# A change to a kernel

A Trainium2 kernel in raw Bass. Each change is traced through the code before it is run; then its result is given, and at the end why.

## The inputs

From the reference program:

~~~python
D_MODEL = 1024
BATCH = 1
SEQ = 128
DEPTH = 1
DEC_BATCH = 1
DEC_SEQ = 512
PAST_LEN = 128
GRID_W = 64
N_HEADS = 4
DM = 2 * D_MODEL
DV = DM // N_HEADS
DQK = DV // 2
N_FGROUPS = 4
DF = D_MODEL
DG = DF // N_FGROUPS
D_FF = ((8 * D_MODEL // 3 + 255) // 256) * 256
CHUNK = 64
N_GATES = 4 * N_HEADS
ALPHA = (2 * DEPTH) ** 0.25
BETA = (8 * DEPTH) ** -0.25
LN_EPS = 1e-5
Q_END = N_HEADS * DQK
K_END = Q_END + N_HEADS * DQK
V_END = K_END + DM
O_END = V_END + DM
G_END = O_END + N_GATES
F_END = G_END + DF
GA_END = F_END + D_MODEL
N_IN = GA_END + D_MODEL
SPLITS = [Q_END, K_END, V_END, O_END, G_END, F_END, GA_END]
kernel_name = 'hybrid_mlstm_fnet_diffusion_step'
_drawn_inputs = setup_inputs
def setup_inputs(seed: int = 0) -> dict:
    key = jax.random.key(seed)
    ks = jax.random.split(key, 20)
    def nrm(k, shape, scale):
        return jax.random.normal(k, shape, jnp.float32) * scale
    x_prompt = nrm(ks[0], (BATCH, SEQ, D_MODEL), 1.0)
    x_sample = nrm(ks[1], (DEC_BATCH, DEC_SEQ, D_MODEL), 1.0)
    c = nrm(ks[2], (DEC_BATCH, D_MODEL), 1.0)
    state_C = nrm(ks[3], (DEC_BATCH, DEPTH, 2, N_HEADS, DV, DQK), 0.1)
    state_n = nrm(ks[4], (DEC_BATCH, DEPTH, 2, N_HEADS, DQK), 0.1)
    state_m = jax.random.uniform(ks[5], (DEC_BATCH, DEPTH, 2, N_HEADS), jnp.float32, 0.0, 2.0)
    c_ctx = nrm(ks[6], (D_MODEL,), 1.0)
    w_mod = nrm(ks[7], (DEPTH, D_MODEL, 6 * D_MODEL), D_MODEL ** -0.5)
    b_mod = nrm(ks[8], (DEPTH, 6 * D_MODEL), 0.02)
    w_in = nrm(ks[9], (DEPTH, D_MODEL, N_IN), D_MODEL ** -0.5)
    gate_base = jnp.array([0.0, 3.0], jnp.float32).reshape(1, 1, 2, 1)
    b_gate = (gate_base + nrm(ks[10], (DEPTH, 2, 2, N_HEADS), 0.1)).reshape(DEPTH, N_GATES)
    mh_gain = 1.0 + nrm(ks[11], (DEPTH, DM), 0.02)
    w_branch_a = nrm(ks[12], (DEPTH, DM, D_MODEL), DM ** -0.5)
    w_branch_b = nrm(ks[13], (DEPTH, DF, D_MODEL), DF ** -0.5)
    w_out = nrm(ks[14], (DEPTH, D_MODEL, D_MODEL), BETA * D_MODEL ** -0.5)
    ln_gain = 1.0 + nrm(ks[15], (DEPTH, 2, D_MODEL), 0.02)
    ln_bias = nrm(ks[16], (DEPTH, 2, D_MODEL), 0.02)
    w_ffn_in = nrm(ks[17], (DEPTH, D_MODEL, 2 * D_FF), D_MODEL ** -0.5)
    w_ffn_out = nrm(ks[18], (DEPTH, D_FF, D_MODEL), BETA * D_FF ** -0.5)
    return {'x_prompt': x_prompt, 'x_sample': x_sample, 'c': c,
            'state_C': state_C, 'state_n': state_n, 'state_m': state_m,
            'c_ctx': c_ctx, 'w_mod': w_mod, 'b_mod': b_mod, 'w_in': w_in, 'b_gate': b_gate,
            'mh_gain': mh_gain, 'w_branch_a': w_branch_a, 'w_branch_b': w_branch_b, 'w_out': w_out,
            'ln_gain': ln_gain, 'ln_bias': ln_bias, 'w_ffn_in': w_ffn_in, 'w_ffn_out': w_ffn_out}
def setup_inputs(seed=0):
    import zlib
    import numpy as np
    out = dict(_drawn_inputs(seed))
    spreads = {}
    factors = {'state_C': 5.045, 'state_n': 8.0, 'state_m': 8.0, 'mh_gain': 8.0}
    for name, (base, spread) in spreads.items():
        noise = np.random.default_rng([zlib.crc32(name.encode()), seed]).standard_normal(out[name].shape)
        drawn = base * np.exp(spread * noise) if base else spread * noise
        out[name] = __import__('jax').numpy.asarray(drawn.astype(out[name].dtype))
    for name, factor in factors.items():
        out[name] = (out[name] * factor).astype(out[name].dtype)
    return out
~~~

## The kernel

This version passes the check below. Parts that the changes do not touch are left out, as marked.

~~~python
from contextlib import ExitStack
import numpy as np
import concourse.bass as bass
from concourse import mybir
F32 = mybir.dt.float32
F32R = mybir.dt.float32r
I32 = mybir.dt.int32
ALU = mybir.AluOpType
ACT = mybir.ActivationFunctionType
P = 128
DMODEL = 1024
NC = 128
NL = 512
NT = NC + NL
TT = NT // P
LT = NL // P
GRID_W = 64
H = 4
DM = 2 * DMODEL
DV = DM // H
DQK = DV // 2
KD = DMODEL // P
KQ = DQK // P
KV = DV // P
NG = 4
DG = DMODEL // NG
CUT = 256
XW = DG + 2
DFF = ((8 * DMODEL // 3 + 255) // 256) * 256
KF = DFF // P
ALPHA = float(np.float32(2.0 ** 0.25))
EPS = 1e-5
QSCALE = DQK ** -0.5
UB = 8
UW = UB * P
FB = KF // 2
FW = FB * P
U_PASS1 = 0
U_B = 2 * NG
U_GA = U_B + 2 * KD
U_HEAD = U_GA + KD
HU = 2 * KQ + 4 + KV
U_MIX = U_HEAD + H * HU
U_OUT = U_MIX + 2 * KD
U_FF1 = U_OUT + KD
U_FF2 = U_FF1 + 2 * KF
U_END = U_FF2 + 2 * KD
NMOD = 6 * KD
MOD1 = 2 * KD
A_F = 0
A_B = A_F + 2 * NG
A_GA = A_B + KD
A_HEAD = A_GA + KD // 2
HA = 7
A_MIX = A_HEAD + HA * H
A_OUT = A_MIX + KD // 2
A_XT = A_OUT + KD // 2
A_FF1 = A_XT + KD // 2
A_FF2 = A_FF1 + KF
MAGIC = float(0x5F3759DF)
def build(nc, wunits, wffo, wmod, xT, cT, bmod, consts, dft_c, dft_l, dft_x, wgate, gate_bias,
# ... lines 62 to 64 left out
    with ctx:
        sem = lambda name: ctx.enter_context(nc.semaphore(name))
        psum = ctx.enter_context(nc.psum_tensor("psum", [P, 8, 512], F32))
        flat = psum[:, :, :].rearrange("p b c -> p (b c)")
        z_dram = nc.dram_tensor("z_dram", [KD, P, NT], F32, kind="Internal").ap()
        ga_dram = nc.dram_tensor("ga_dram", [KD, P, NT], F32, kind="Internal").ap()
        yg_dram = nc.dram_tensor("yg_dram", [H, KV, P, NT], F32, kind="Internal").ap()
        x1_dram = nc.dram_tensor("x1_dram", [KD, P, NT], F32, kind="Internal").ap()
        top = [(nc.sbuf_base + 63) // 64 * 64]
        def at(name, shape, dt, cursor):
            t = nc.alloc_sbuf_tensor_at(name, shape, dt, offset=cursor[0])
            size = int(np.prod(shape[1:])) * 4
            cursor[0] += (size + 63) // 64 * 64
            assert cursor[0] <= nc.sbuf_usable_end, (name, cursor[0])
            return t
# ... lines 80 to 90 left out
        em_t = keep("em_t", [P, TT, 4, 32])
# ... lines 92 to 95 left out
        m0b = keep("m0b", [P, 2, H])
# ... lines 97 to 111 left out
        wg = keep("wg", [P, 2])
# ... lines 113 to 163 left out
        ch = [h_end]
# ... lines 165 to 171 left out
        v_lo = at("v_lo", [P, TT, DV], F32R, ch)
        og = at("og", [P, KV, NT], F32, ch)
        r_sb = at("r_sb", [P, 2, NT], F32, ch)
        w_sb = at("w_sb", [P, LT + 1, P], F32, ch)
        i_sb = at("i_sb", [P, 2, P], F32, ch)
        qi_f = at("qi_f", [P, 2, KQ, P], F32, ch)
        p_hi = at("p_hi", [P, 2, LT + 1, P], F32R, ch)
        p_lo = at("p_lo", [P, 2, LT + 1, P], F32R, ch)
# ... lines 180 to 234 left out
        c_in = sem("c_in")
# ... lines 236 to 239 left out
        taken = [sem("taken_a"), sem("taken_b")]
# ... lines 241 to 257 left out
        gates_ok = sem("gates_ok")
        em_acc = sem("em_acc")
        em_ok = sem("em_ok")
        m_stored = sem("m_stored")
# ... lines 262 to 271 left out
        e_ok = sem("e_ok")
        s_done = sem("s_done")
        s_free = sem("s_free")
        p_f_ok = sem("p_f_ok")
        p_hi_ok = sem("p_hi_ok")
        p_ok = sem("p_ok")
        den_done = sem("den_done")
        den_read = sem("den_read")
# ... lines 280 to 285 left out
        yg_ok = sem("yg_ok")
# ... lines 287 to 321 left out
        y_stored = sem("y_stored")
        def joined(pair):
            a = 2 * pair * 512 + 512 - CUT
            return flat[:, a:a + NT]
        def grids(pair):
            a = 2 * pair * 512 + 512 - NC
            return flat[:, a:a + NT]
        def two(ap):
            return ap.rearrange("p (a b) -> p a b", a=2)
        def wlat(tt):
            return slice(NC + P * tt, NC + P * tt + P)
        N_SMALL = 12
        block = ctx.enter_context(nc.Block())
        @block.sync
        def _(sp):
# ... lines 337 to 357 left out
                for r in range(2):
                    sp.wait_ge(mod_done, 2 * i + r + MOD1 - 1)
                    sp.dma_start(mod_ring[:, r, :], wmod[2 * i + r + MOD1]).then_inc(mod2_in[r], 16)
            with sp.Fori(0, H) as h:
                sp.wait_ge(c_ok, h + 1)
                sp.wait_ge(mod_done, NMOD)
                sp.wait_ge(em_ok, 2)
# ... lines 365 to 430 left out
            def split(u, slot, first, combine=False, ring=(raw, w_hi, w_lo), n_in=None):
                src, hi, lo = (t[:, slot, :] for t in ring)
                pool.wait_ge(raw_in[slot], n_in)
                if not first:
                    pool.wait_ge(units_done, u - 1)
                if combine:
                    half = UW // 2
                    pool.tensor_tensor(wb_sum[:, 0:half], src[:, 0:half], src[:, half:UW], ALU.add)
                    pool.tensor_tensor(wb_sum[:, half:UW], src[:, half:UW], src[:, 0:half], ALU.subtract)\
                        .then_inc(w_half, 1)
                return src, hi, lo
            def rounded(src, hi):
                pool.tensor_tensor(hi, src, zero[:, 0:1].broadcast_to([P, src.shape[1]]), ALU.add)\
                    .then_inc(w_half, 1)
            def rest(src, hi, lo):
                pool.tensor_tensor(lo, src, hi.bitcast(F32), ALU.subtract).then_inc(w_split, 1)
# ... lines 447 to 487 left out
        def _(pe):
# ... lines 489 to 503 left out
            def mod_unit(slot, ring, landed, value, col):
                pe.wait_ge(landed, value)
                for k in range(KD):
                    ins = mm(psum[:, 7, bass.ds(col, 2)], ring[:, slot, k * P:(k + 1) * P], c_silu[:, k, :],
                             start=(k == 0), stop=(k == KD - 1))
                ins.then_inc(mod_done, 1)
            def mod_pair(i):
                for r in range(2):
                    mod_unit(r, mod_ring, mod2_in[r], 16 * i + 16, 2 * (MOD1 + r) + 4 * i)
# ... lines 513 to 580 left out
            with pe.Fori(0, H) as h:
                U = U_HEAD + HU * h
                A = A_HEAD + HA * h
                def project(pair, tile, unit, slot):
                    pe.wait_ge(taken[pair], A + tile + 1)
                    unit_cols(joined(pair), U + unit, slot, h_hi, h_lo)
                def scores(u):
                    if u == 0:
                        pe.wait_ge(v_ok, 5 * h + 2)
                    else:
                        pe.wait_ge(s_free, 5 * h + u)
                    srcs = range(LT) if u < LT else range(1)
                    tq = wlat(u) if u < LT else slice(0, NC)
                    for s in srcs:
                        sk = wlat(s) if u < LT else slice(0, NC)
                        n = 0
                        for d in range(KQ):
                            for a, b in ((k_hi, q_hi), (k_hi, q_lo), (k_lo, q_hi)):
                                ins = mm(psum[:, 4, s * P:(s + 1) * P], a[:, d, sk], b[:, d, tq],
                                         start=(n == 0), stop=(n == 3 * KQ - 1))
                                n += 1
                    ins.then_inc(s_done, 1)
                def numer(u):
                    buf = u % 2
                    if u == 0:
                        pe.wait_ge(v_ok, 5 * h + 5)
                        pe.wait_ge(c_ok, h + 2)
                    else:
                        pe.wait_ge(den_read, 5 * h + u)
                        pe.wait_ge(num_free, 5 * h + u)
                    if u >= 2:
                        pe.wait_ge(yg_ok, 5 * h + u)
                    pe.wait_ge(p_ok, 5 * h + u + 1)
                    blocks = [list(range(u + 1)), list(range(u, LT))] if u < LT else [[0], [0]]
                    starts = [0, u + 1] if u < LT else [0, 1]
                    for part in range(2):
                        for d in range(2):
                            jobs = []
                            for n, s in enumerate(blocks[d]):
                                pos = starts[d] + n
                                hi, lo = p_hi[:, buf, pos, :], p_lo[:, buf, pos, :]
                                if part == 0:
                                    jobs += [(hi, ones_r[:, 0:2]), (lo, ones_r[:, 0:2])]
                                else:
                                    vt = s + 1 if u < LT else 0
                                    jobs += [(hi, v_hi[:, vt, :]), (lo, v_hi[:, vt, :]), (hi, v_lo[:, vt, :])]
                            if u < LT:
                                for k in range(KQ):
                                    hi, lo = qi_hi[:, buf, d, k, :], qi_lo[:, buf, d, k, :]
                                    a, b = ((n0_hi[:, h, d, k, :], n0_lo[:, h, d, k, :]) if part == 0
                                            else (c_hi[:, d, k, :], c_lo[:, d, k, :]))
                                    jobs += [(hi, a), (lo, a), (hi, b)]
                            out = psum[:, 7, 2 * d:2 * d + 2] if part == 0 else psum[:, 5 + d, :]
                            for n, (a, b) in enumerate(jobs):
                                ins = mm(out, a, b, start=(n == 0), stop=(n == len(jobs) - 1))
                        ins.then_inc(num_done if part else den_done, 1)
                def turn(u):
                    pe.wait_ge(hn_ok, 5 * h + u + 1)
                    pe.wait_ge(den_read, 5 * h + min(u + 2, 5))
                    if u >= 1:
                        pe.wait_ge(yg_ok, 5 * h + u + 1)
                    for v in range(KV):
                        ins = pe.transpose(psum[:, 7, v * P:(v + 1) * P], hn_sb[:, v * P:(v + 1) * P], ident)
                    ins.then_inc(t_done, 1)
# ... lines 645 to 667 left out
                                         stop=(k == KD - 1 and n == 2))
                    ins.then_inc(units_done, 1)
                project(1, 2, 8, 0)
                pe.wait_ge(v_ok, 5 * h + 1)
                project(0, 2, 9, 1)
                scores(0)
                project(1, 3, 10, 0)
                scores(1)
                numer(0)
                project(0, 3, 11, 1)
                pe.wait_ge(taken[1], A + 5)
                for k in range(KQ):
                    ins = pe.transpose(psum[:, 2, k * P:(k + 1) * P], k_c[:, k, :], ident)
                ins.then_inc(kt_done, 1)
                scores(2)
                numer(1)
                turn(0)
                scores(3)
                numer(2)
                turn(1)
                scores(4)
                numer(3)
                turn(2)
                numer(4)
                turn(3)
                pe.wait_ge(kw_ok, h + 1)
                for v in range(KV + 1):
                    p, tile = v % 2, 4 + (v + 1) // 2
# ... lines 696 to 702 left out
                        ins = mm(psum[:, 2 * p, :], a, b[:, :, :].rearrange("p a b -> p (a b)"),
                                 start=(n == 0), stop=(n == len(jobs) - 1))
                    ins.then_inc(st_done, 1)
                turn(4)
            with pe.Fori(0, KD // 2) as i:
                for p in range(2):
                    pe.wait_ge(taken[p], A_MIX + i + 1)
# ... lines 710 to 753 left out
        def _(act):
            A_ = act.activation
# ... lines 756 to 816 left out
            A_(enm_t[:], em_t[:, :, 2:4, :], ACT.Exp, scale=-1.0).then_inc(em_ok, 1)
            act.wait_ge(m_stored, 32)
            act.wait_ge(z_stored, 16 * (KD + 1))
            for r in range(2):
                act.wait_ge(ga_stored[r], 16 * (KD // 2 + 1))
            with act.Fori(0, H) as h:
                U = U_HEAD + HU * h
                A = A_HEAD + HA * h
                def gate(v):
                    pair = 1 - v % 2
                    act.wait_ge(units_done, U + 8 + v + 1)
                    A_(og[:, v, :], joined(pair), ACT.Tanh, scale=0.5).then_inc(taken[pair], 1)
                def weights(u):
                    act.wait_ge(diag_ok, 5 * h + u + 1)
                    if u == LT:
                        A_(w_sb[:, 0:2, :], w_sb[:, 0:2, :], ACT.Exp).then_inc(e_ok, 1)
                        return
                    A_(w_sb[:, u:u + 2, :], w_sb[:, u:u + 2, :], ACT.Exp)
                    for s in range(u):
                        A_(w_sb[:, s, :], r_sb[:, 0, wlat(u)], ACT.Exp, bias=em_t[:, 1 + s, 0, bass.ds(h, 1)])
                    for s in range(u + 1, LT):
                        A_(w_sb[:, s + 1, :], r_sb[:, 1, wlat(u)], ACT.Exp, bias=em_t[:, 1 + s, 1, bass.ds(h, 1)])
                    for d in range(2):
                        ins = A_(i_sb[:, d, :], r_sb[:, d, wlat(u)], ACT.Exp, bias=m0b[:, d, bass.ds(h, 1)])
                    ins.then_inc(e_ok, 1)
                def p_round(u):
                    act.wait_ge(p_f_ok, 5 * h + u + 1)
                    if u >= 2:
                        act.wait_ge(num_done, 5 * h + u - 1)
                    if u < LT:
                        A_(p_hi[:, u % 2, :, :], w_sb[:], ACT.Copy)
                        A_(qi_hi[:, u % 2, :, :, :], qi_f[:], ACT.Copy).then_inc(p_hi_ok, 1)
                    else:
                        A_(p_hi[:, u % 2, 0:2, :], w_sb[:, 0:2, :], ACT.Copy).then_inc(p_hi_ok, 1)
                def forward(u):
                    act.wait_ge(rec_ok, 5 * h + u + 1)
                    act.wait_ge(num_done, 5 * h + u + 1)
                    A_(h_sb[:], psum[:, 5, :], ACT.Copy, scale=rec[:, 0:1]).then_inc(hf_ok, 1)
                def store(u):
                    tok = wlat(u) if u < LT else slice(0, NC)
                    act.wait_ge(yg_ok, 5 * h + u + 2)
                    act.dma_start(yg_dram[h, :, :, tok].rearrange("v p t -> p v t"), yg_sb[:])\
                        .then_inc(yg_stored, 16)
                def qk(n, dst, scale):
                    act.wait_ge(units_done, U + n + 1)
                    A_(dst[:, n % 2, :], joined(n % 2), ACT.Copy, scale=scale).then_inc(qk_hi_ok, 1)
                qk(0, q_hi, 1.0)
                for d in range(2):
                    act.wait_ge(r_done, 2 * h + d + 1)
                    A_(r_sb[:, d, :], joined(2 + d), ACT.Copy).then_inc(r_ok, 1)
                qk(1, q_hi, 1.0)
                qk(2, k_hi, QSCALE)
                qk(3, k_hi, QSCALE)
                act.wait_ge(c_in, 16 * h + 16)
                A_(c_hi[:], c_raw[:], ACT.Copy).then_inc(c_hi_ok, 1)
                act.wait_ge(units_done, U + 8)
                for tt in range(TT):
                    A_(v_hi[:, tt, :], psum[:, (0, 4, 5, 6, 7)[tt], :], ACT.Copy).then_inc(v_hi_ok, 1)
                weights(0)
                gate(0)
                gate(1)
                p_round(0)
                weights(1)
                gate(2)
                p_round(1)
                forward(0)
                weights(2)
                gate(3)
                p_round(2)
                forward(1)
                weights(3)
                store(0)
                p_round(3)
                forward(2)
                weights(4)
                store(1)
                p_round(4)
                act.wait_ge(taken[1], A + 6)
                A_(kw_hi[:], kw_f[:], ACT.Copy).then_inc(kw_hi_ok, 1)
                forward(3)
                store(2)
                forward(4)
                store(3)
                for v in range(KV + 1):
                    p, tile = v % 2, 4 + (v + 1) // 2
                    act.wait_ge(st_done, 5 * h + v + 1)
                    if v < KV:
                        act.wait_ge(st_stored[p], 32 * h + 16 * (v // 2) + 16)
                        A_(st_sb[:, p, :], psum[:, 2 * p, :], ACT.Copy).then_inc(taken[p], 1)
                        act.wait_ge(taken[p], A + tile + 2)
                        act.dma_start(new_C[:, h, v * P:(v + 1) * P, :].rearrange("a p d -> p a d"),
                                      st_sb[:, p, :].rearrange("p (a d) -> p a d", a=2)).then_inc(st_stored[p], 16)
                    else:
                        act.wait_ge(nn_stored, 16 * h + 16)
                        A_(nn_sb[:], psum[0:1, 2 * p, :], ACT.Copy).then_inc(taken[p], 1)
                        act.wait_ge(taken[p], A + tile + 2)
                        act.dma_start(new_n[:, h, :].unsqueeze(0),
                                      nn_sb[:, :].rearrange("p (a d) -> p a d", a=2)).then_inc(nn_stored, 16)
                store(4)
            with act.Fori(0, H * KV // 4) as i:
                for r in range(4):
                    act.wait_ge(ygs_in[r], 16 * i + 16)
                    A_(yg_hi[:, 4 * i + r, :], yg_st[:, r, :], ACT.Copy,
                       scale=gain_h[:, bass.ds(4 * i + r, 1)]).then_inc(ygs_hi_ok, 1)
            with act.Fori(0, KD) as j:
                act.wait_ge(m_f_ok, j + 1)
# ... lines 923 to 959 left out
        def _(v):
            steps = [0]
            def own(ins, value=None):
                steps[0] += 1
                ins.then_inc(dve, 1)
                v.wait_ge(dve, steps[0] if value is None else value(steps[0]))
            def sub(out, a, b):
                return v.tensor_tensor(out, a, b.bitcast(F32), ALU.subtract)
# ... lines 968 to 984 left out
            def h_rest(k):
                v.wait_ge(h_hi_ok, k + 1)
                sub(h_lo[:, k, :], x_sb[:, k, :], h_hi[:, k, :]).then_inc(h_ok, 1)
# ... lines 988 to 1051 left out
            own(v.tensor_tensor(h2_b[:], mod_sb[:, 4 * KD:5 * KD, :], lb, ALU.mult))
            own(v.tensor_tensor(h2_b[:], h2_b[:], mod_sb[:, 3 * KD:4 * KD, :], ALU.add))
            base = steps[0]
            PER_HEAD = 92
            with v.Fori(0, H) as h:
                U = U_HEAD + HU * h
                A = A_HEAD + HA * h
                steps[0] = 0
                def chain(ins):
                    steps[0] += 1
                    ins.then_inc(dve, 1)
                    v.wait_ge(dve, h * PER_HEAD + (base + steps[0]))
                def diag(u):
                    if u == 0:
                        v.wait_ge(r_ok, 2 * h + 2)
                        v.wait_ge(em_ok, 2)
                    else:
                        v.wait_ge(p_ok, 5 * h + u)
                    pos, tile, tok = (u, 1 + u, wlat(u)) if u < LT else (0, 0, slice(0, NC))
                    v.scalar_tensor_tensor(out=w_sb[:, pos, :], in0=r_sb[:, 0, tok],
                                           scalar=em_t[:, tile, 0, bass.ds(h, 1)], in1=mask_f,
                                           op0=ALU.add, op1=ALU.add)
                    v.scalar_tensor_tensor(out=w_sb[:, pos + 1, :], in0=r_sb[:, 1, tok],
                                           scalar=em_t[:, tile, 1, bass.ds(h, 1)], in1=mask_b,
                                           op0=ALU.add, op1=ALU.add).then_inc(diag_ok, 1)
                def probs(u):
                    v.wait_ge(e_ok, 5 * h + u + 1)
                    if u == LT:
                        chain(v.tensor_copy(wg[:, 0:1], w_sb[:, 0, NC - 1:NC]))
                        chain(v.tensor_copy(wg[:, 1:2], w_sb[:, 1, 0:1]))
                    v.wait_ge(s_done, 5 * h + u + 1)
                    if u < LT:
                        s4 = psum[:, 4, :].rearrange("p (s t) -> p s t", t=P)
                        v.tensor_tensor(w_sb[:, 0:u + 1, :], w_sb[:, 0:u + 1, :], s4[:, 0:u + 1, :], ALU.mult)
                        v.tensor_tensor(w_sb[:, u + 1:, :], w_sb[:, u + 1:, :], s4[:, u:, :], ALU.mult)\
                            .then_inc(s_free, 1)
                        for d in range(2):
                            ins = v.tensor_tensor(qi_f[:, d, :, :], q_f[:, :, u * P:(u + 1) * P],
                                                  i_sb[:, d, :].unsqueeze(1).broadcast_to([P, KQ, P]), ALU.mult)
                        ins.then_inc(p_f_ok, 1)
                    else:
                        s1 = psum[:, 4, 0:P]
                        v.tensor_tensor(w_sb[:, 0, :], w_sb[:, 0, :], s1, ALU.mult)
                        v.tensor_tensor(w_sb[:, 1, :], w_sb[:, 1, :], s1, ALU.mult).then_inc(s_free, 1)
                        v.wait_ge(s_free, 5 * h + 5)
                        v.sem_inc(p_f_ok, 1)
                def p_rest(u):
                    v.wait_ge(p_hi_ok, 5 * h + u + 1)
                    if u < LT:
                        sub(p_lo[:, u % 2, :, :], w_sb[:], p_hi[:, u % 2, :, :])
                        sub(qi_lo[:, u % 2, :, :, :], qi_f[:], qi_hi[:, u % 2, :, :, :]).then_inc(p_ok, 1)
                    else:
                        sub(p_lo[:, u % 2, 0:2, :], w_sb[:, 0:2, :], p_hi[:, u % 2, 0:2, :]).then_inc(p_ok, 1)
                def combine(u):
                    tile = 1 + u if u < LT else 0
                    v.wait_ge(den_done, 5 * h + u + 1)
                    den = psum[:, 7, 0:4].rearrange("p (a b) -> p a b", b=2)[:, :, 0]
                    chain(v.scalar_tensor_tensor(out=den_sb[:], in0=den, scalar=-1.0, in1=enm_t[:, tile, :, h],
                                                 op0=ALU.mult, op1=ALU.max))
                    v.tensor_tensor(den_sb[:], den, den_sb[:], ALU.max).then_inc(den_read, 1)
                    v.wait_ge(den_read, 5 * h + u + 1)
                    v.reciprocal(rec[:], den_sb[:]).then_inc(rec_ok, 1)
                    v.wait_ge(rec_ok, 5 * h + u + 1)
                    v.wait_ge(hf_ok, 5 * h + u + 1)
                    v.scalar_tensor_tensor(out=h_sb[:], in0=psum[:, 6, :], scalar=rec[:, 1:2], in1=h_sb[:],
                                           op0=ALU.mult, op1=ALU.add).then_inc(num_free, 1)
                    v.wait_ge(num_free, 5 * h + u + 1)
                    chain(v.bn_stats(stats[:, 0, 0, :], h_sb[:]))
                    v.sem_inc(stats_seen, 1)
                    chain(v.bn_aggr(mv[:, 0, :], stats[:, 0, 0, :]))
                    chain(v.tensor_scalar(nt_v[:], mv[:, 0, 1:2], EPS, None, ALU.add))
                    chain(v.tensor_scalar(nt_a[:].bitcast(I32), nt_v[:].bitcast(I32), 1, None,
                                          ALU.logical_shift_right))
                    chain(v.tensor_scalar(nt_y[:].bitcast(I32), nt_a[:].bitcast(I32), -1.0, MAGIC,
                                          ALU.mult, ALU.add))
                    for _n in range(4):
                        chain(v.scalar_tensor_tensor(out=nt_a[:], in0=nt_y[:], scalar=nt_v[:, 0:1], in1=nt_y[:],
                                                     op0=ALU.mult, op1=ALU.mult))
                        chain(v.tensor_scalar(nt_a[:], nt_a[:], -0.5, 1.5, ALU.mult, ALU.add))
                        chain(v.tensor_tensor(nt_y[:], nt_y[:], nt_a[:], ALU.mult))
                    if u >= 1:
                        v.wait_ge(t_done, 5 * h + u)
                    v.tensor_scalar(hn_sb[:], h_sb[:], mv[:, 0, 0:1], nt_y[:, 0:1], ALU.subtract, ALU.mult)\
                        .then_inc(hn_ok, 1)
                def gated(u):
                    tok = wlat(u) if u < LT else slice(0, NC)
                    v.wait_ge(t_done, 5 * h + u + 1)
                    v.wait_ge(taken[0], A + 5)
                    v.wait_ge(taken[1], A + 5)
                    v.wait_ge(yg_stored, 80 * h + 16 * u + 16)
                    v.scalar_tensor_tensor(out=yg_sb[:], in0=og[:, :, tok], scalar=1.0,
                                           in1=psum[:, 7, :].rearrange("p (v t) -> p v t", t=P),
                                           op0=ALU.add, op1=ALU.mult).then_inc(yg_ok, 1)
                v.tensor_scalar(r_head[:], r_rows[:], onehot[:, bass.ds(h, 1)], None, ALU.mult).then_inc(rh_ok, 1)
                for n in range(4):
                    v.wait_ge(qk_hi_ok, 4 * h + n + 1)
                    src = joined(n % 2)
                    if n < 2:
                        v.tensor_copy(q_f[:, n, :], src[:, NC:NT])
                        sub(q_lo[:, n, :], src, q_hi[:, n, :]).then_inc(taken[n % 2], 1)
                    else:
                        v.tensor_scalar(k_c[:, n % 2, :], src[:, 0:NC], QSCALE, None, ALU.mult)
                        v.scalar_tensor_tensor(out=k_lo[:, n % 2, :], in0=src, scalar=QSCALE,
                                               in1=k_hi[:, n % 2, :].bitcast(F32), op0=ALU.mult,
                                               op1=ALU.subtract).then_inc(taken[n % 2], 1)
                v.wait_ge(c_hi_ok, h + 1)
                sub(c_lo[:], c_raw[:], c_hi[:]).then_inc(c_ok, 1)
                diag(0)
                for tt in range(TT):
                    v.wait_ge(v_hi_ok, 5 * h + tt + 1)
                    sub(v_lo[:, tt, :], psum[:, (0, 4, 5, 6, 7)[tt], :], v_hi[:, tt, :]).then_inc(v_ok, 1)
                probs(0)
                p_rest(0)
                diag(1)
                probs(1)
                p_rest(1)
                combine(0)
                diag(2)
                probs(2)
                p_rest(2)
                combine(1)
                gated(0)
                diag(3)
                probs(3)
                p_rest(3)
                combine(2)
                gated(1)
                diag(4)
                probs(4)
                p_rest(4)
                v.wait_ge(kt_done, h + 1)
                v.tensor_scalar(kw_f[:, 0, :], psum[:, 2, 0:DQK], wg[:, 0:1], None, ALU.mult)
                v.tensor_scalar(kw_f[:, 1, :], psum[:, 2, 0:DQK], wg[:, 1:2], None, ALU.mult).then_inc(taken[1], 1)
                v.wait_ge(kw_hi_ok, h + 1)
                sub(kw_lo[:], kw_f[:], kw_hi[:]).then_inc(kw_ok, 1)
                combine(3)
                gated(2)
# ... lines 1189 to 1212 left out
            def residual(i, p, unit, a_first, landed, st, rt, gcol):
                j = 2 * i + p
                v.wait_ge(units_done, unit)
                v.wait_ge(landed[p], 16 * i + 16)
                src = joined(p)
                for g, span in enumerate((slice(0, NC), slice(NC, NT))):
                    ins = v.scalar_tensor_tensor(out=rt[:, p, span], in0=src[:, span],
                                                 scalar=mod_sb[:, gcol + j, g:g + 1],
                                                 in1=st[:, p, span], op0=ALU.mult, op1=ALU.add)
                ins.then_inc(taken[p], 1)
# ... lines 1223 to 1272 left out
_OUTS = [("y_prompt", (NC, DMODEL)), ("y_sample", (NL, DMODEL)), ("new_C", (2, H, DV, DQK)),
# ... lines 1274 to 1293 left out
def const_block():
    s, t = np.arange(P)[:, None], np.arange(P)[None, :]
    out = np.zeros((P, 5 * P + H), np.float32)
    out[:, 0:P] = np.eye(P)
    out[:, P:2 * P] = np.where(s <= t, 0.0, -1e30)
    out[:, 2 * P:3 * P] = np.where(s >= t, 0.0, -1e30)
    out[0:H, 3 * P:4 * P] = 1.0
    out[32:32 + H, 4 * P:5 * P] = 1.0
    for h in range(H):
        out[h, 5 * P + h] = out[32 + h, 5 * P + h] = 1.0
    return out
def blocks(w):
    k, n = w.shape
    return w.reshape(k // P, P, n // P, P).transpose(2, 1, 0, 3).reshape(n // P, P, k)
def kernel(**inputs):
# ... lines 1309 to 1315 left out
    wg = w_in[:, cuts[4]:g_end]
# ... lines 1317 to 1359 left out
    for name, value in arrays.items():
        value = np.ascontiguousarray(value)
        host[f"in_{name}"] = value
        args.append(nc.dram_tensor(f"in_{name}", value.shape, F32, kind="ExternalInput").ap())
    for name, shape in _OUTS:
        args.append(nc.dram_tensor(f"out_{name}", shape, F32, kind="ExternalOutput").ap())
# ... lines 1366 to 1370 left out
~~~

## The check

Each version is built for the chip and then run in the instruction-level simulator with its race detector on. The run must end, and the outputs must be finite and agree with the reference within bounds. A version can fail by a data race, a semaphore race, a deadlock, NaN or inf, wrong values, a read of memory that it has not written, or a refusal by the build. The simulator fills memory that was never written with NaN and refuses most reads of bytes that still belong to an earlier tile.

## Change 1, to the kernel above

~~~diff
--- before.py
+++ after.py
@@ -172,8 +172,8 @@
         v_lo = at("v_lo", [P, TT, DV], F32R, ch)
         og = at("og", [P, KV, NT], F32, ch)
         r_sb = at("r_sb", [P, 2, NT], F32, ch)
-        w_sb = at("w_sb", [P, LT + 1, P], F32, ch)
-        i_sb = at("i_sb", [P, 2, P], F32, ch)
+        w_sb = at("w_sb", [P, 2, LT + 1, P], F32, ch)
+        i_sb = at("i_sb", [P, 2, 2, P], F32, ch)
         qi_f = at("qi_f", [P, 2, KQ, P], F32, ch)
         p_hi = at("p_hi", [P, 2, LT + 1, P], F32R, ch)
         p_lo = at("p_lo", [P, 2, LT + 1, P], F32R, ch)
@@ -328,6 +328,9 @@
             return flat[:, a:a + NT]
         def two(ap):
             return ap.rearrange("p (a b) -> p a b", a=2)
+        O_PAIR = (1, 0, 0, 1)
+        def den_at(u):
+            return psum[:, (3, 1, 1, 3, 1)[u], 0:4]
         def wlat(tt):
             return slice(NC + P * tt, NC + P * tt + P)
         N_SMALL = 12
@@ -358,6 +361,7 @@
                 for r in range(2):
                     sp.wait_ge(mod_done, 2 * i + r + MOD1 - 1)
                     sp.dma_start(mod_ring[:, r, :], wmod[2 * i + r + MOD1]).then_inc(mod2_in[r], 16)
+            sp.wait_ge(m_stored, 32)
             with sp.Fori(0, H) as h:
                 sp.wait_ge(c_ok, h + 1)
                 sp.wait_ge(mod_done, NMOD)
@@ -606,10 +610,9 @@
                         pe.wait_ge(v_ok, 5 * h + 5)
                         pe.wait_ge(c_ok, h + 2)
                     else:
-                        pe.wait_ge(den_read, 5 * h + u)
                         pe.wait_ge(num_free, 5 * h + u)
-                    if u >= 2:
-                        pe.wait_ge(yg_ok, 5 * h + u)
+                    if u < 2:
+                        pe.wait_ge(taken[1 - u], A + 4 + u)
                     pe.wait_ge(p_ok, 5 * h + u + 1)
                     blocks = [list(range(u + 1)), list(range(u, LT))] if u < LT else [[0], [0]]
                     starts = [0, u + 1] if u < LT else [0, 1]
@@ -630,13 +633,12 @@
                                     a, b = ((n0_hi[:, h, d, k, :], n0_lo[:, h, d, k, :]) if part == 0
                                             else (c_hi[:, d, k, :], c_lo[:, d, k, :]))
                                     jobs += [(hi, a), (lo, a), (hi, b)]
-                            out = psum[:, 7, 2 * d:2 * d + 2] if part == 0 else psum[:, 5 + d, :]
+                            out = den_at(u)[:, 2 * d:2 * d + 2] if part == 0 else psum[:, 5 + d, :]
                             for n, (a, b) in enumerate(jobs):
                                 ins = mm(out, a, b, start=(n == 0), stop=(n == len(jobs) - 1))
                         ins.then_inc(num_done if part else den_done, 1)
                 def turn(u):
                     pe.wait_ge(hn_ok, 5 * h + u + 1)
-                    pe.wait_ge(den_read, 5 * h + min(u + 2, 5))
                     if u >= 1:
                         pe.wait_ge(yg_ok, 5 * h + u + 1)
                     for v in range(KV):
@@ -668,28 +670,27 @@
                                          stop=(k == KD - 1 and n == 2))
                     ins.then_inc(units_done, 1)
                 project(1, 2, 8, 0)
+                scores(0)
                 pe.wait_ge(v_ok, 5 * h + 1)
                 project(0, 2, 9, 1)
-                scores(0)
-                project(1, 3, 10, 0)
                 scores(1)
                 numer(0)
-                project(0, 3, 11, 1)
+                project(0, 3, 10, 0)
+                scores(2)
+                numer(1)
+                turn(0)
+                project(1, 3, 11, 1)
                 pe.wait_ge(taken[1], A + 5)
                 for k in range(KQ):
                     ins = pe.transpose(psum[:, 2, k * P:(k + 1) * P], k_c[:, k, :], ident)
                 ins.then_inc(kt_done, 1)
-                scores(2)
-                numer(1)
-                turn(0)
                 scores(3)
                 numer(2)
+                scores(4)
                 turn(1)
-                scores(4)
                 numer(3)
                 turn(2)
                 numer(4)
-                turn(3)
                 pe.wait_ge(kw_ok, h + 1)
                 for v in range(KV + 1):
                     p, tile = v % 2, 4 + (v + 1) // 2
@@ -703,6 +704,7 @@
                         ins = mm(psum[:, 2 * p, :], a, b[:, :, :].rearrange("p a b -> p (a b)"),
                                  start=(n == 0), stop=(n == len(jobs) - 1))
                     ins.then_inc(st_done, 1)
+                turn(3)
                 turn(4)
             with pe.Fori(0, KD // 2) as i:
                 for p in range(2):
@@ -823,31 +825,32 @@
                 U = U_HEAD + HU * h
                 A = A_HEAD + HA * h
                 def gate(v):
-                    pair = 1 - v % 2
+                    pair = O_PAIR[v]
                     act.wait_ge(units_done, U + 8 + v + 1)
                     A_(og[:, v, :], joined(pair), ACT.Tanh, scale=0.5).then_inc(taken[pair], 1)
                 def weights(u):
                     act.wait_ge(diag_ok, 5 * h + u + 1)
+                    w, inter = w_sb[:, u % 2], i_sb[:, u % 2]
                     if u == LT:
-                        A_(w_sb[:, 0:2, :], w_sb[:, 0:2, :], ACT.Exp).then_inc(e_ok, 1)
+                        A_(w[:, 0:2, :], w[:, 0:2, :], ACT.Exp).then_inc(e_ok, 1)
                         return
-                    A_(w_sb[:, u:u + 2, :], w_sb[:, u:u + 2, :], ACT.Exp)
+                    A_(w[:, u:u + 2, :], w[:, u:u + 2, :], ACT.Exp)
                     for s in range(u):
-                        A_(w_sb[:, s, :], r_sb[:, 0, wlat(u)], ACT.Exp, bias=em_t[:, 1 + s, 0, bass.ds(h, 1)])
+                        A_(w[:, s, :], r_sb[:, 0, wlat(u)], ACT.Exp, bias=em_t[:, 1 + s, 0, bass.ds(h, 1)])
                     for s in range(u + 1, LT):
-                        A_(w_sb[:, s + 1, :], r_sb[:, 1, wlat(u)], ACT.Exp, bias=em_t[:, 1 + s, 1, bass.ds(h, 1)])
+                        A_(w[:, s + 1, :], r_sb[:, 1, wlat(u)], ACT.Exp, bias=em_t[:, 1 + s, 1, bass.ds(h, 1)])
                     for d in range(2):
-                        ins = A_(i_sb[:, d, :], r_sb[:, d, wlat(u)], ACT.Exp, bias=m0b[:, d, bass.ds(h, 1)])
+                        ins = A_(inter[:, d, :], r_sb[:, d, wlat(u)], ACT.Exp, bias=m0b[:, d, bass.ds(h, 1)])
                     ins.then_inc(e_ok, 1)
                 def p_round(u):
                     act.wait_ge(p_f_ok, 5 * h + u + 1)
                     if u >= 2:
                         act.wait_ge(num_done, 5 * h + u - 1)
                     if u < LT:
-                        A_(p_hi[:, u % 2, :, :], w_sb[:], ACT.Copy)
+                        A_(p_hi[:, u % 2, :, :], w_sb[:, u % 2, :, :], ACT.Copy)
                         A_(qi_hi[:, u % 2, :, :, :], qi_f[:], ACT.Copy).then_inc(p_hi_ok, 1)
                     else:
-                        A_(p_hi[:, u % 2, 0:2, :], w_sb[:, 0:2, :], ACT.Copy).then_inc(p_hi_ok, 1)
+                        A_(p_hi[:, u % 2, 0:2, :], w_sb[:, u % 2, 0:2, :], ACT.Copy).then_inc(p_hi_ok, 1)
                 def forward(u):
                     act.wait_ge(rec_ok, 5 * h + u + 1)
                     act.wait_ge(num_done, 5 * h + u + 1)
@@ -865,6 +868,8 @@
                     act.wait_ge(r_done, 2 * h + d + 1)
                     A_(r_sb[:, d, :], joined(2 + d), ACT.Copy).then_inc(r_ok, 1)
                 qk(1, q_hi, 1.0)
+                weights(0)
+                weights(1)
                 qk(2, k_hi, QSCALE)
                 qk(3, k_hi, QSCALE)
                 act.wait_ge(c_in, 16 * h + 16)
@@ -872,31 +877,27 @@
                 act.wait_ge(units_done, U + 8)
                 for tt in range(TT):
                     A_(v_hi[:, tt, :], psum[:, (0, 4, 5, 6, 7)[tt], :], ACT.Copy).then_inc(v_hi_ok, 1)
-                weights(0)
                 gate(0)
+                p_round(0)
                 gate(1)
-                p_round(0)
-                weights(1)
-                gate(2)
+                weights(2)
                 p_round(1)
                 forward(0)
-                weights(2)
-                gate(3)
+                weights(3)
+                gate(2)
                 p_round(2)
                 forward(1)
-                weights(3)
+                weights(4)
+                gate(3)
                 store(0)
                 p_round(3)
                 forward(2)
-                weights(4)
                 store(1)
                 p_round(4)
                 act.wait_ge(taken[1], A + 6)
                 A_(kw_hi[:], kw_f[:], ACT.Copy).then_inc(kw_hi_ok, 1)
                 forward(3)
                 store(2)
-                forward(4)
-                store(3)
                 for v in range(KV + 1):
                     p, tile = v % 2, 4 + (v + 1) // 2
                     act.wait_ge(st_done, 5 * h + v + 1)
@@ -912,6 +913,8 @@
                         act.wait_ge(taken[p], A + tile + 2)
                         act.dma_start(new_n[:, h, :].unsqueeze(0),
                                       nn_sb[:, :].rearrange("p (a d) -> p a d", a=2)).then_inc(nn_stored, 16)
+                forward(4)
+                store(3)
                 store(4)
             with act.Fori(0, H * KV // 4) as i:
                 for r in range(4):
@@ -1052,7 +1055,7 @@
             own(v.tensor_tensor(h2_b[:], mod_sb[:, 4 * KD:5 * KD, :], lb, ALU.mult))
             own(v.tensor_tensor(h2_b[:], h2_b[:], mod_sb[:, 3 * KD:4 * KD, :], ALU.add))
             base = steps[0]
-            PER_HEAD = 92
+            PER_HEAD = 77
             with v.Fori(0, H) as h:
                 U = U_HEAD + HU * h
                 A = A_HEAD + HA * h
@@ -1065,47 +1068,49 @@
                     if u == 0:
                         v.wait_ge(r_ok, 2 * h + 2)
                         v.wait_ge(em_ok, 2)
-                    else:
-                        v.wait_ge(p_ok, 5 * h + u)
+                    elif u >= 2:
+                        v.wait_ge(p_ok, 5 * h + u - 1)
+                    w = w_sb[:, u % 2]
                     pos, tile, tok = (u, 1 + u, wlat(u)) if u < LT else (0, 0, slice(0, NC))
-                    v.scalar_tensor_tensor(out=w_sb[:, pos, :], in0=r_sb[:, 0, tok],
+                    v.scalar_tensor_tensor(out=w[:, pos, :], in0=r_sb[:, 0, tok],
                                            scalar=em_t[:, tile, 0, bass.ds(h, 1)], in1=mask_f,
                                            op0=ALU.add, op1=ALU.add)
-                    v.scalar_tensor_tensor(out=w_sb[:, pos + 1, :], in0=r_sb[:, 1, tok],
+                    v.scalar_tensor_tensor(out=w[:, pos + 1, :], in0=r_sb[:, 1, tok],
                                            scalar=em_t[:, tile, 1, bass.ds(h, 1)], in1=mask_b,
                                            op0=ALU.add, op1=ALU.add).then_inc(diag_ok, 1)
                 def probs(u):
+                    w = w_sb[:, u % 2]
                     v.wait_ge(e_ok, 5 * h + u + 1)
                     if u == LT:
-                        chain(v.tensor_copy(wg[:, 0:1], w_sb[:, 0, NC - 1:NC]))
-                        chain(v.tensor_copy(wg[:, 1:2], w_sb[:, 1, 0:1]))
+                        chain(v.tensor_copy(wg[:, 0:1], w[:, 0, NC - 1:NC]))
+                        chain(v.tensor_copy(wg[:, 1:2], w[:, 1, 0:1]))
                     v.wait_ge(s_done, 5 * h + u + 1)
                     if u < LT:
                         s4 = psum[:, 4, :].rearrange("p (s t) -> p s t", t=P)
-                        v.tensor_tensor(w_sb[:, 0:u + 1, :], w_sb[:, 0:u + 1, :], s4[:, 0:u + 1, :], ALU.mult)
-                        v.tensor_tensor(w_sb[:, u + 1:, :], w_sb[:, u + 1:, :], s4[:, u:, :], ALU.mult)\
+                        v.tensor_tensor(w[:, 0:u + 1, :], w[:, 0:u + 1, :], s4[:, 0:u + 1, :], ALU.mult)
+                        v.tensor_tensor(w[:, u + 1:, :], w[:, u + 1:, :], s4[:, u:, :], ALU.mult)\
                             .then_inc(s_free, 1)
                         for d in range(2):
                             ins = v.tensor_tensor(qi_f[:, d, :, :], q_f[:, :, u * P:(u + 1) * P],
-                                                  i_sb[:, d, :].unsqueeze(1).broadcast_to([P, KQ, P]), ALU.mult)
+                                                  i_sb[:, u % 2, d, :].unsqueeze(1).broadcast_to([P, KQ, P]), ALU.mult)
                         ins.then_inc(p_f_ok, 1)
                     else:
                         s1 = psum[:, 4, 0:P]
-                        v.tensor_tensor(w_sb[:, 0, :], w_sb[:, 0, :], s1, ALU.mult)
-                        v.tensor_tensor(w_sb[:, 1, :], w_sb[:, 1, :], s1, ALU.mult).then_inc(s_free, 1)
+                        v.tensor_tensor(w[:, 0, :], w[:, 0, :], s1, ALU.mult)
+                        v.tensor_tensor(w[:, 1, :], w[:, 1, :], s1, ALU.mult).then_inc(s_free, 1)
                         v.wait_ge(s_free, 5 * h + 5)
                         v.sem_inc(p_f_ok, 1)
                 def p_rest(u):
                     v.wait_ge(p_hi_ok, 5 * h + u + 1)
                     if u < LT:
-                        sub(p_lo[:, u % 2, :, :], w_sb[:], p_hi[:, u % 2, :, :])
+                        sub(p_lo[:, u % 2, :, :], w_sb[:, u % 2, :, :], p_hi[:, u % 2, :, :])
                         sub(qi_lo[:, u % 2, :, :, :], qi_f[:], qi_hi[:, u % 2, :, :, :]).then_inc(p_ok, 1)
                     else:
-                        sub(p_lo[:, u % 2, 0:2, :], w_sb[:, 0:2, :], p_hi[:, u % 2, 0:2, :]).then_inc(p_ok, 1)
+                        sub(p_lo[:, u % 2, 0:2, :], w_sb[:, u % 2, 0:2, :], p_hi[:, u % 2, 0:2, :]).then_inc(p_ok, 1)
                 def combine(u):
                     tile = 1 + u if u < LT else 0
                     v.wait_ge(den_done, 5 * h + u + 1)
-                    den = psum[:, 7, 0:4].rearrange("p (a b) -> p a b", b=2)[:, :, 0]
+                    den = den_at(u).rearrange("p (a b) -> p a b", b=2)[:, :, 0]
                     chain(v.scalar_tensor_tensor(out=den_sb[:], in0=den, scalar=-1.0, in1=enm_t[:, tile, :, h],
                                                  op0=ALU.mult, op1=ALU.max))
                     v.tensor_tensor(den_sb[:], den, den_sb[:], ALU.max).then_inc(den_read, 1)
@@ -1124,7 +1129,7 @@
                                           ALU.logical_shift_right))
                     chain(v.tensor_scalar(nt_y[:].bitcast(I32), nt_a[:].bitcast(I32), -1.0, MAGIC,
                                           ALU.mult, ALU.add))
-                    for _n in range(4):
+                    for _n in range(3):
                         chain(v.scalar_tensor_tensor(out=nt_a[:], in0=nt_y[:], scalar=nt_v[:, 0:1], in1=nt_y[:],
                                                      op0=ALU.mult, op1=ALU.mult))
                         chain(v.tensor_scalar(nt_a[:], nt_a[:], -0.5, 1.5, ALU.mult, ALU.add))
@@ -1154,29 +1159,30 @@
                         v.scalar_tensor_tensor(out=k_lo[:, n % 2, :], in0=src, scalar=QSCALE,
                                                in1=k_hi[:, n % 2, :].bitcast(F32), op0=ALU.mult,
                                                op1=ALU.subtract).then_inc(taken[n % 2], 1)
+                    if n == 1:
+                        diag(0)
+                        diag(1)
                 v.wait_ge(c_hi_ok, h + 1)
                 sub(c_lo[:], c_raw[:], c_hi[:]).then_inc(c_ok, 1)
-                diag(0)
                 for tt in range(TT):
                     v.wait_ge(v_hi_ok, 5 * h + tt + 1)
                     sub(v_lo[:, tt, :], psum[:, (0, 4, 5, 6, 7)[tt], :], v_hi[:, tt, :]).then_inc(v_ok, 1)
                 probs(0)
                 p_rest(0)
-                diag(1)
+                diag(2)
                 probs(1)
                 p_rest(1)
+                diag(3)
                 combine(0)
-                diag(2)
                 probs(2)
                 p_rest(2)
+                diag(4)
                 combine(1)
                 gated(0)
-                diag(3)
                 probs(3)
                 p_rest(3)
                 combine(2)
                 gated(1)
-                diag(4)
                 probs(4)
                 p_rest(4)
                 v.wait_ge(kt_done, h + 1)
~~~

### Trace

1. The hunks in order.
- `w_sb` becomes `[P, 2, LT+1, P]` and `i_sb` `[P, 2, 2, P]`. Later buffers on cursor `ch` move by 2560 + 1024 = 3584 bytes.
- New `O_PAIR = (1,0,0,1)` and `den_at(u)`: banks 3,1,1,3,1, columns 0:4.
- SP waits `m_stored` 32 before its head loop.
- `numer` drops its `den_read` and `yg_ok` waits and adds `taken[1-u]` for u = 0, 1. Denominators leave bank 7.
- `turn` drops its `den_read` wait.
- PE order: `scores(0)` earlier, unit 10 in pair 0, unit 11 in pair 1, `turn(3)` after the state loop.
- ACT: gates follow `O_PAIR`, weights use slot u%2 and run earlier, `forward(4)`/`store(3)` follow the state loop.
- DVE: `PER_HEAD` 77, `diag` double-buffered and earlier, three Newton rounds.

2. Does `PER_HEAD` match? One `combine` chains 1 (denominator) + 5 (bn_stats, bn_aggr, add, shift, magic) + 3·3 = 15. Five give 75, and the two `wg` copies make 77. The old sum, 5·18 + 2 = 92, agrees with the old constant. Three rounds take a start error near 3e-2 to about 2e-3, then 5e-6, then below fp32 resolution. Values hold.

3. Are the `taken` counts still paired? From `project`'s wait `A + tile + 1`, tile 2 asks for A+3 after two q/k reads, so there is an initial 1. Pair 0: A+3 after q/k, gate(1) A+4, gate(2) A+5, state copies v=0,2,4 up to A+8, which is the next A+1 with HA = 7. Pair 1: A+3, gate(0) A+4, gate(3) A+5, `kw_f` A+6, v=1,3 up to A+8. `project(0,3,10,0)` asks taken[0] ≥ A+4, gate(1)'s read of unit 9. `project(1,3,11,1)` asks taken[1] ≥ A+4, gate(0)'s read of unit 8. Gate v waits for `U + 8 + v + 1` and reads the pair its unit used.

4. Do the denominators clash in banks 1 and 3? `joined(0)` covers columns 256..895 (banks 0,1) and `joined(1)` 1280..1919 (banks 2,3), so both contain the four columns.
- u=0, bank 3: `pe.wait_ge(taken[1 - u], A + 4 + u)` is taken[1] ≥ A+4, gate(0) finished. The next writer of bank 3 is unit 11, after `numer(1)`, which waited `num_free` 5h+1; DVE raises that after waiting on `den_read` for u=0.
- u=1, bank 1: taken[0] ≥ A+5, gate(2) has read unit 10.
- u=2, bank 1: `num_free` 5h+2 follows the read of u=1.
- u=3, bank 3: PE already waited taken[1] ≥ A+5, gate(3). Key transposes sit in bank 2, a different bank.
- u=4, bank 1: num_free 5h+4 is past the u=2 read. The state matmuls write banks 0 and 2 only. The next head's unit 0 touches bank 1 after `turn(4)`, whose hn_ok 5h+5 follows the u=4 read.
The `start` clears hit only a bank with no open group, since the two d groups run one after the other. The Trainium skill's PSUM page gives the zero region as the whole bank, and no other partial sum lives there.

5. Bank 7 without `den_read`? Within a head it now holds the r rows of `joined(3)`, v tile 4 and the transposes. `turn(0)` follows numer(0)'s v_ok 5h+5. `turn(u)` for u ≥ 1 waits yg_ok 5h+u+1; with the initial 1 seen in `store`'s 5h+u+2, this means gated(u-1) has read. Banks 5 and 6 stay under `num_free`, which follows hf_ok and the bank 6 read. The v projection of the next head has its waits in left-out lines.

6. Does `scores(0)` read k and q too early? It waits v_ok 5h+2, raised by DVE after all four q/k residuals. The Trainium skill's PSUM page states the VectorE queue is strict FIFO, and the printed DVE also waits on `c_hi_ok` and `v_hi_ok` in between. Bank 4's v tile is the second, so the same value frees it. The v_ok 5h+1 wait still precedes pair 0's overwrite of bank 0.

7. Slots of `w_sb` and `i_sb`. `diag(2)` waits p_ok 5h+1, `diag(3)` 5h+2, `diag(4)` 5h+3: each is p_rest(u-2) complete, so probs, p_round and p_rest on that slot are finished. `weights(u)` waits diag_ok, so its `i_sb` write comes after probs(u-2) read it. For the next head, diag(0) and diag(1) overwrite data read by p_rest(4) and p_rest(3); their p_ok released numer(4) and numer(3), whose `den_done` DVE has consumed in combine.

8. `qi_f` remains single. Does probs(1) overwrite it while qi_lo(0) reads? diag(2) lies between and waits p_ok 5h+1. Probs(2) has diag(3) with 5h+2 in front, probs(3) has diag(4) with 5h+3. ACT's copy was waited in p_rest. Closed.

9. Deadlock, first part of a head. DVE issues diag(0), diag(1) after qk_hi_ok 4h+2; ACT has issued r copies and qk(1) before `weights(0)`, so that passes. PE: numer(0) needs gate(0) and p_ok 5h+1; ACT runs gate(0), p_round(0). Numer(1) needs gate(2), which sits behind forward(0) and weights(3); diag(3) is before combine(0), and combine(0) needs only numer(0) and forward(0). Unit 10 is issued before numer(1).

10. Deadlock, middle. combine(1) needs turn(0), forward(1). gated(0) needs taken[1] ≥ A+5: gate(3) needs unit 11, behind turn(0) on PE, and weights(4), whose diag(4) precedes combine(1). Probs(3) needs scores(3), issued before numer(2). scores(4) before turn(1) needs s_free 5h+4 from probs(3), which follows gated(0) and does not need turn(1). combine(2) then gets turn(1), gated(1) gets store(0), and store(1) precedes p_round(4), whose probs(4) comes after gated(1). No cycle.

11. Deadlock, end. numer(4) needs combine(3): forward(3) is before the state loop, and combine(3) needs t_done 5h+3 from turn(2), before numer(4). store(2) needs gated(2), which needs turn(2). State copies then alternate with matmuls and need no combine(4). Afterwards turn(3) has hn_ok 5h+4 and yg_ok 5h+4; combine(4)'s hn write waits on turn(3); forward(4) is next on ACT. store(3) before store(4) gives gated(4) its yg_stored 80h+80. The DVE tail after gated(2) is left out.

12. SP's new wait: can it hang? ACT already waits m_stored 32 before its head loop, and two stores of 16 cannot sit inside a four-trip loop. SP's head 1 asks c_ok 2, which needs ACT in head 0, so stores after SP's loop would already hang. The issuing lines are left out. The shift of 3584 bytes changes which earlier buffers lie under later ones; the wait orders SP's loads behind the m stores. The layout total and other overlaps cannot be formed.

13. Operands: each DVE operation has one PSUM input, `den_at(u)` is a plain [P,4] view, and writers exist for each new slot position: diag and ACT fill positions 0..4 for u < 4, and 0:2 for u = 4. Closed.

14. No fault was met. The riskiest new access is the u=1 denominator in bank 1, closed by `pe.wait_ge(taken[1 - u], A + 4 + u)`. The remaining risk is the shifted layout. The forecast is a pass.

Verdict before the run: it passes the check (chance of passing: 85 in 100).

### Result

The version passed the check.

## Why change 1 passed

A near version failed with a data race:

~~~text
RaceCondition: Single-core race (core 0)
WRITE(c_raw_138) without proper synchronization with prior op READ(em_rows_120) that updates m_stored to 16, but this WRITE only waited on m_stored >= 0. Both are SDMA packets (numbered per (queue, engine) ring, over the whole run, in the order their producers registered them): prior is packets on HWDGE queue of Activation (qActDynamicHW) engines 0,1,2,3 (#17 on engine 0); current is packets on HWDGE queue of SP (qSPDynamicHW) engines 0,1,2,3,4,5,6,7,8,9,10,11,12,13,14,15 (#93 on engine 0): different DMA queues, and nothing but a waited semaphore orders packets across queues. Remedy: wait the  [cut]
[cut]
~~~

From that version to this one:

~~~diff
--- before.py
+++ after.py
@@ -329,6 +329,7 @@
         def two(ap):
             return ap.rearrange("p (a b) -> p a b", a=2)
+        O_PAIR = (1, 0, 0, 1)
         def den_at(u):
-            return psum[:, 1 + 2 * (u % 2), NT - CUT:NT - CUT + 4]
+            return psum[:, (3, 1, 1, 3, 1)[u], 0:4]
         def wlat(tt):
             return slice(NC + P * tt, NC + P * tt + P)
@@ -361,4 +362,5 @@
                     sp.wait_ge(mod_done, 2 * i + r + MOD1 - 1)
                     sp.dma_start(mod_ring[:, r, :], wmod[2 * i + r + MOD1]).then_inc(mod2_in[r], 16)
+            sp.wait_ge(m_stored, 32)
             with sp.Fori(0, H) as h:
                 sp.wait_ge(c_ok, h + 1)
@@ -610,4 +612,6 @@
                     else:
                         pe.wait_ge(num_free, 5 * h + u)
+                    if u < 2:
+                        pe.wait_ge(taken[1 - u], A + 4 + u)
                     pe.wait_ge(p_ok, 5 * h + u + 1)
                     blocks = [list(range(u + 1)), list(range(u, LT))] if u < LT else [[0], [0]]
@@ -672,9 +676,9 @@
                 scores(1)
                 numer(0)
-                project(1, 3, 10, 0)
+                project(0, 3, 10, 0)
                 scores(2)
                 numer(1)
                 turn(0)
-                project(0, 3, 11, 1)
+                project(1, 3, 11, 1)
                 pe.wait_ge(taken[1], A + 5)
                 for k in range(KQ):
@@ -822,5 +826,5 @@
                 A = A_HEAD + HA * h
                 def gate(v):
-                    pair = 1 - v % 2
+                    pair = O_PAIR[v]
                     act.wait_ge(units_done, U + 8 + v + 1)
                     A_(og[:, v, :], joined(pair), ACT.Tanh, scale=0.5).then_inc(taken[pair], 1)
~~~

The easiest place to break was SBUF reuse. The near version's message names both sides: a write of `c_raw`, issued from SP, over bytes that a DMA on the Activation queue reads as `em_rows`, with nothing that orders the write after that read. The read raises `m_stored` to 16, and the write had waited only for `m_stored >= 0`.

The version that passes adds `sp.wait_ge(m_stored, 32)` before SP's head loop. The loop's `em_ok` wait does not cover the DMA read. The rule comes from the message (different queues, only a waited semaphore orders them) and from the Trainium skill's DMA page: a dependent DMA must wait for the full completion count. With two stores on one semaphore, only 32 shows that both have finished.

The kernel before the change has no such SP wait. Its buffers lay 3584 bytes lower after `i_sb`, so the overlap is likely new. The declarations of `c_raw` and `em_rows` are left out, so this stays likely.

The denominator banks were the second risk. `pe.wait_ge(taken[1 - u], A + 4 + u)` asks taken[1] ≥ A+4 for bank 3 and taken[0] ≥ A+5 for bank 1, after gate(0) and gate(2) have read those pairs. The near version lacks this wait too; it keeps its denominators in columns 384 to 387, outside both `joined` ranges but still in banks 1 and 3, which those ranges also use. The printed part of its message reports nothing about those banks, and no run shows the passing layout without the wait.

On a chip. No chip run of this version is shown, and a pass in the simulator leaves that open.

The trace in hindsight. The forecast was right. Step 12 met the deciding line and gave its use: it orders SP's loads behind the m stores. It could not name `c_raw` over `em_rows`, since those declarations are left out. Step 14 ranked the bank 1 denominator first, while the run that failed points at `m_stored`. The recounts hold: 5·15 + 2 = 77, 5·18 + 2 = 92, both `taken` chains end at A+8, and the shift is 2560 + 1024 = 3584 bytes. Steps 5, 7, 11 and 12 lean on left-out lines. The pass settles, for the simulator, the doubts about the DVE tail after gated(2), the layout's fit and its other overlaps.

To carry over. When a change enlarges buffers in an address-reused SBUF region, check every DMA load into a shifted buffer against DMA stores still reading the old tenant. A wait for the compute that filled the old bytes is not enough; when the queues differ, the load must be ordered by a waited semaphore behind the stores' full completion.
